# A change to a kernel

A Trainium2 kernel in raw Bass. Each change is traced through the code before it is run; then its result is given, and at the end why.

## The inputs

From the reference program:

~~~python
D_MODEL = 1024
BATCH = 1
SEQ = 256
DEPTH = 2
N_HEADS = 8
N_KV_HEADS = 2
HEAD_DIM = 64
GQA_GROUP = N_HEADS // N_KV_HEADS
ATTN_WIDTH = N_HEADS * HEAD_DIM
KV_WIDTH = N_KV_HEADS * HEAD_DIM
WINDOW = 128
BLOCK = 128
ROPE_THETA = 500000.0
ROT_DIM = HEAD_DIM // 4
POOL_SIZES = (2, 4, 8, 16)
POOL_WIDTH = D_MODEL // 2
POOL_GROUP = POOL_WIDTH // len(POOL_SIZES)
N_BRANCHES = 2
IN_WIDTH = ATTN_WIDTH + 2 * KV_WIDTH + POOL_WIDTH + N_BRANCHES * D_MODEL
D_FF = 2816
EPS = 1e-6
SSD_D_INNER = D_MODEL
SSD_HEADDIM = 64
SSD_HEADS = SSD_D_INNER // SSD_HEADDIM
SSD_GROUPS = 2
SSD_HPG = SSD_HEADS // SSD_GROUPS
SSD_STATE = 128
SSD_CONV = 4
SSD_CHUNK = 128
SSD_CONV_DIM = SSD_D_INNER + 2 * SSD_GROUPS * SSD_STATE
RET_HEADS = 4
RET_QK_DIM = 128
RET_HEAD_V = D_MODEL // RET_HEADS
RET_CHUNK = 128
ROPE_BASE = 10000.0
ATT_Q_HEADS = 16
ATT_KV_HEADS = 2
ATT_GROUP = ATT_Q_HEADS // ATT_KV_HEADS
ATT_HEAD_DIM = D_MODEL // ATT_Q_HEADS
ATT_BLOCK = 128
REL_BUCKETS = 32
def setup_inputs(seed=0):
    out = dict(first_inputs(seed))
    for name, value in second_inputs(seed + 1).items():
        if name != "x":
            out[name + "_2"] = value
    return out
def setup_inputs(seed=0):
    import zlib
    import numpy as np
    out = dict(_drawn_inputs(seed))
    spreads = {}
    factors = {'b_gate': 5.766, 'attn_sink': 8.0, 'attn_sinks_2': 6.973}
    for name, (base, spread) in spreads.items():
        noise = np.random.default_rng([zlib.crc32(name.encode()), seed]).standard_normal(out[name].shape)
        drawn = base * np.exp(spread * noise) if base else spread * noise
        out[name] = __import__('jax').numpy.asarray(drawn.astype(out[name].dtype))
    for name, factor in factors.items():
        out[name] = (out[name] * factor).astype(out[name].dtype)
    return out
~~~

## The kernel

This version passes the check below. Parts that the changes do not touch are left out, as marked.

~~~python
from contextlib import ExitStack
import numpy as np
import concourse.bass as bass
from concourse import mybir
ALU = mybir.AluOpType
ACT = mybir.ActivationFunctionType
AX = mybir.AxisListType
F32 = mybir.dt.float32
F32R = mybir.dt.float32r
ds = bass.ds
P = 128
EPS = 1e-6
# ... lines 13 to 32 left out
WORK = (
    [("pool", 2), ("mixp", 2), ("qkT", 3), ("scores00", 4), ("scores01", 4), ("probsT00", 4), ("probsT01", 4),
     ("turn_y", 4)],
    [("rqkT", 4), ("decay", 4), ("qkT", 5), ("scores00", 4), ("ret", 4), ("probsT00", 4), ("scores01", 4), ("turn_r", 4),
# ... lines 37 to 39 left out
SPLITS = (
    [("mixp", 2), ("turn_y", 4)],
    [("turn_r", 4), ("turn_s", 4), ("turn_y", 4)],
)
CHUNKS = (
    [("q", (0,)), ("kv", (1,)), ("p", (0,)), ("gate", (1, 0, 1)), ("pv0", (0,)), ("gate_b", (1,)), ("br_p", (1, 1)),
     ("br_a", (0, 1))],
    [("rqk", (0, 1)), ("akv", (0,)), ("aq", (1, 0)), ("rv", (1, 0)), ("rg", (1, 0)), ("gate_r", (1, 0)), ("pv0", (1,)),
     ("br_r", (0, 1)), ("gate_a0", (0,)), ("pv1", (1,)), ("gate_a1", (0,)), ("xbc", (1, 0, 1)), ("br_a", (0, 1)),
# ... lines 49 to 51 left out
def tables(depth):
# ... lines 53 to 67 left out
    for b in range(2):
        for l in range(depth):
            ends = [chunks.use((b, l, name), c) for name in (("br_s",) if b else ("br_a",)) for c in range(2)]
# ... lines 71 to 80 left out
def build(nc, a):
    depth, dm, d_ff = a["ffn1_w1"].shape
    kd = dm // P
# ... lines 84 to 101 left out
    with ExitStack() as ctx:
# ... lines 103 to 110 left out
        xt_hi = sb("xt_hi", [P, kd, 2 * P], F32R)
        xt_lo = sb("xt_lo", [P, kd, 2 * P], F32R)
        yt_hi = sb("yt_hi", [P, kd, 2 * P], F32R)
        yt_lo = sb("yt_lo", [P, kd, 2 * P], F32R)
        after = nc.alloc_sbuf_tensor_at("after", [P, 16, 2, P], F32, offset=nc.sbuf_base - 2 * kd * 2 * P * 4)
        ident = sb("ident", [P, P])
        field = sb("field", [P, 14400])
# ... lines 118 to 149 left out
        A = dict(
            gate=[view(0, 2, dm), view(2048, 2, dm)],
# ... lines 152 to 168 left out
        B = dict(q=view(11776, 2, dm), oT=view(11776, 4, 2 * P), k=view(13824, 2, P), v=view(14080, 2, P),
                 kk=view(2048, 2, 2, P), kT=view(3072, 2, 2 * P), qT=view(8192, 8, 2 * P), gate=view(9728, 2, dm), e=places)
        S = dict(rows=view(2048, 2, 1536), padded=view(5120, 12, 2 * P + 3), z=view(2048, 2, dm), cb=view(4096, 2, 3 * P),
                 conv=lambda t: view(11776 + 256 * t if t < 10 else 9216 + 256 * (t - 10), 2 * P),
                 skip=view(7168, 2, dm), xdt=view(5120, 2, dm), gate=view(9728, 2, dm), seg=view(11776, 6, 3 * P),
# ... lines 174 to 204 left out
        dve_step = sem("dve_step")
# ... lines 206 to 225 left out
        conv_ready = sem("conv_ready")
# ... lines 227 to 293 left out
        def gain(name):
            return {"f1": 0, "m": 8, "f2": 16, "s": 24, "ret": 32}[name]
# ... lines 296 to 512 left out
        def _(pe):
# ... lines 514 to 549 left out
            def first_chunk(stage, pos, out, early=lambda: None):
                for r in range(2):
                    for q in range(2):
                        slot, n = unit_count(pos + q)
                        pe.wait_ge(unit_split[slot], n + 1)
                        for t in range(4):
# ... lines 556 to 560 left out
                            last = product(xt_hi, xt_lo, kt, r, pos + q, t * 512, 512, out(r), kt == 0, kt == kd - 1)
                        last.then_inc(unit_used[slot], 1)
            def ffn(block, name, l):
# ... lines 564 to 567 left out
                def gate_up_rows(pos, j, q, r):
# ... lines 569 to 572 left out
                    for t in range(4):
                        kt = 4 * q + t
                        last = product(xt_hi, xt_lo, kt, r, pos + q, t * 512, 512, work[2 + r][:, :],
                                       kt == 0, kt == kd - 1)
# ... lines 577 to 588 left out
                def down_part(pos, r, c, k0, first=False, end=False):
                    slot, n = unit_count(pos)
                    for t in range(2):
                        last = product(yt_hi, yt_lo, k0 + t, r, pos, t * dm + c * half, half,
# ... lines 593 to 656 left out
            def project_out(block, l, pos):
                def rows(c, q, r, turn_name=None):
# ... lines 659 to 664 left out
                    for t in range(4):
# ... lines 666 to 668 left out
                        last = product(yt_hi, yt_lo, kt, r, u, t * 512, 512, acc[2 * r + c][:, :], kt == 0, kt == kd - 1)
# ... lines 670 to 724 left out
            def turn_mixed(block, l, c):
                turn(block, l, "turn_y", mixed2 if block else A["gate"][0], (2 * c, 2 * c + 1), lambda i: pe.wait_ge(
                    mixed_ready, events(block, l, (4, 4), 2 * c + 2)))
            def mixer1(l):
                m = first_unit[0, l, "m"]
                xt, yt = (xt_hi, xt_lo), (yt_hi, yt_lo)
                upper = (yt_hi[:, 4:8, :], yt_lo[:, 4:8, :])
                pair, _ = count("chunks", 0, l, "q")
                def rows(name, i, q, r):
                    part(0, l, name, i, q, m + {"gate": 5 + 2 * i, "gate_b": 11, "br_p": 13 + i, "br_a": 15 + i}[name] + q, r,
                         upper if name == "br_a" else yt if name == "br_p" else xt, units=1 if name[:2] == "br" else 2)
# ... lines 736 to 741 left out
                both("gate", 0, 0)
# ... lines 743 to 753 left out
                rows("gate", 0, 1, 0)
# ... lines 755 to 761 left out
                rows("gate", 0, 1, 1)
# ... lines 763 to 768 left out
                both("gate", 1, 0)
# ... lines 770 to 772 left out
                both("gate", 1, 1)
                scores(0, l, 0, 1, lambda hp: A["qT"][:, hp, :], lambda hp: A["qT"][:, 4 + hp // 2, :])
                both("gate", 2, 0)
                both("gate", 2, 1)
# ... lines 777 to 788 left out
                both("br_a", 0, 0)
                rows("br_a", 1, 0, 0)
                turn_mixed(0, l, 0)
                rows("br_a", 1, 0, 1)
                project_out(0, l, m + 17)
            def mixer2(l):
                m = first_unit[1, l, "m"]
                xt, yt = (xt_hi, xt_lo), (yt_hi, yt_lo)
# ... lines 797 to 829 left out
                transposed("qkT", B["q"], 8)
                both("rv", 1, 0, 12)
                pe.wait_ge(rows_ready, events(1, l, ROWS, 2))
                transposed("qkT", B["kk"].rearrange("p r g n -> p r (g n)"), 2, 4)
# ... lines 834 to 836 left out
                def attend(g, r):
                    scores(1, l, g, r, lambda hp: B["qT"][:, 4 * g + hp, :], lambda hp: B["kT"][:, g, :])
                def turn_probs(g, r):
                    probs_turned(1, l, g, r, B["e"])
                def gather(g, r):
                    values(1, l, g, r, B["e"], B["v"], lambda hp: g)
# ... lines 843 to 847 left out
                for i in range(4):
                    r, hp = divmod(i, 2)
                    bank, filled = fill(1, l, "ret", i)
# ... lines 851 to 867 left out
                turn(1, l, "turn_r", R["g"], range(4), lambda i: pe.wait_ge(ret_ready, l + 1))
                both("gate_r", 1, 1, 20)
                turn_probs(0, 1)
                both("br_r", 0, 0, 22, yt, "turn_r")
                gather(0, 1)
                attend(1, 0)
                both("br_r", 0, 1, 22, yt, "turn_r")
# ... lines 875 to 898 left out
                both("br_a", 0, 0, 36, yt)
# ... lines 900 to 904 left out
                both("br_a", 0, 1, 36, yt)
                turn_xbc((4, 5))
                chunk("br_a", 1, 38, yt)
# ... lines 908 to 979 left out
        def _(act):
# ... lines 981 to 989 left out
            def turn_hi(block, l, name, pairs, dst, k0, scale):
                for i in pairs:
                    bank, n = count("work", block, l, name, i)
                    act.wait_ge(work_filled[bank], n)
                    for t in range(2):
                        s = vec[:, scale[2 * i + t]:scale[2 * i + t] + 1] if isinstance(scale, list) else scale
                        last = nc.scalar.activation(dst[:, k0 + 2 * i + t, :], work[bank][:, t * 256:(t + 1) * 256],
                                                    ACT.Copy, scale=s)
                    last.then_inc(hi_turned, 1)
# ... lines 999 to 1017 left out
            def turn_hi_rows(stage, r, pairs):
                g = gain(stages[stage][2])
# ... lines 1020 to 1068 left out
            def ffn(block, name, l):
# ... lines 1070 to 1077 left out
                def hidden_halves(step):
                    act.wait_ge(hidden_turned, steps_before + (step + 1))
                    nc.scalar.copy(yt_hi[:, 0:2, :], work[0][:, :].rearrange("p (t n) -> p t n", t=2)) \
                        .then_inc(hidden_hi, 1)
                def hidden_row(r):
                    act.wait_ge(hidden_turned, steps_before + (steps + r))
                    nc.scalar.copy(yt_hi[:, 2:4, r * P:(r + 1) * P],
# ... lines 1085 to 1130 left out
            def gate(block, l, name, i, g, k):
# ... lines 1132 to 1152 left out
            def values_high(block, l, g):
                pair, _ = count("chunks", block, l, f"pv{g}")
                for c in range(2):
                    act.wait_ge(pv_done, events(block, l, [4 * n for n in PASSES], 4 * g + 2 + c + 1))
                    nc.scalar.copy(yt_hi[:, 4 + 2 * c:6 + 2 * c, :], acc[2 * pair + c][:, :].rearrange("p (t n) -> p t n", t=2)) \
# ... lines 1158 to 1164 left out
            def mixer1(l):
                m = first_unit[0, l, "m"]
                at = [m + 4]
                def through(u):
                    while at[0] <= m + u:
                        split(at[0])
                        at[0] += 1
# ... lines 1172 to 1176 left out
                                            (slice(P, 2 * P), lambda r: A["v"][:, r, :])])
                through(6)
                take(0, l, "p", 0, m + 4, [(slice(0, 512), lambda r: A["p"][:, r, :])])
                through(8)
                for i in range(2):
                    copy_bank(0, l, "pool", i, A["pooled"][:, 2 * i:2 * i + 2, :])
                through(9)
                turn_hi(0, l, "mixp", range(2), yt_hi, 0, [24 + t for t in range(4)])
                for i in range(3):
                    copy_bank(0, l, "qkT", i, A["qT"][:, 2 * i:2 * i + 2, :])
                through(10)
                gate(0, l, "gate", 0, A["gate"][0][:, :, 0:512], 0)
                through(11)
                softmax(0, l, 0, 0, A["e"])
                through(12)
                scale_probs(0, l, 0, 0, A["e"])
                gate(0, l, "gate", 1, A["gate"][0][:, :, 512:1024], 1)
                softmax(0, l, 0, 1, A["e"])
                copy_probs(0, l, 0, 0, A["e"])
                through(13)
                scale_probs(0, l, 0, 1, A["e"])
                gate(0, l, "gate", 2, A["gate"][1][:, :, 0:512], 2)
                through(15)
                copy_probs(0, l, 0, 1, A["e"])
                through(16)
                gate(0, l, "gate_b", 0, A["gate"][1][:, :, 512:1024], 3)
                values_high(0, l, 0)
                through(19)
                turn_hi(0, l, "turn_y", range(2), yt_hi, 0, 0.5)
                through(20)
                turn_hi(0, l, "turn_y", range(2, 4), yt_hi, 0, 0.5)
                through(22)
                enter(number[0, l, "f2"], "add")
            def mixer2(l):
                m = first_unit[1, l, "m"]
                at = [m + 4]
                def ahead(n):
                    for _ in range(n):
                        split(at[0])
                        at[0] += 1
                def through(u):
                    ahead(m + u + 1 - at[0])
                def rows(name, c, last, dst, func=ACT.Copy):
                    take(1, l, name, c, m + last, [(slice(0, 512), lambda r: dst[:, r, c * 512:(c + 1) * 512])], func)
                ahead(1)
                act.wait_ge(rs_ready, norm_count(1, l, "pre_m", 1))
                rows("rqk", 0, 1, R["qk"])
                through(5)
                rows("rqk", 1, 3, R["qk"])
                through(6)
                take(1, l, "akv", 0, m + 5, [(slice(0, P), lambda r: B["k"][:, r, :]),
                                             (slice(P, 2 * P), lambda r: B["v"][:, r, :]),
                                             (slice(2 * P, KV), lambda r: dt_x[:, r, :])])
                through(8)
                rows("aq", 0, 7, B["q"])
                through(10)
                rows("aq", 1, 9, B["q"])
                for i in range(4):
                    copy_bank(1, l, "rqkT", i, R["qT"][:, 2 * i:2 * i + 2, :])
                through(13)
                rows("rv", 0, 11, R["v"])
                for i in range(4):
                    copy_bank(1, l, "qkT", i, B["qT"][:, 2 * i:2 * i + 2, :])
                through(14)
                copy_bank(1, l, "qkT", 4, B["kT"])
                through(15)
                rows("rv", 1, 13, R["v"])
                through(16)
                softmax(1, l, 0, 0, B["e"])
                act.wait_ge(dt_abs_ready, l + 1)
                nc.scalar.activation(dt_e[:, :, :], dt_abs[:, :, :], ACT.Exp, scale=-1.0)
                nc.scalar.activation(a_exp, row[:, 16:32], ACT.Exp).then_inc(dt_exp_ready, 1)
                through(17)
                scale_probs(1, l, 0, 0, B["e"])
                rows("rg", 0, 15, R["g"], ACT.Silu)
                through(19)
                rows("rg", 1, 17, R["g"], ACT.Silu)
                copy_probs(1, l, 0, 0, B["e"])
                through(21)
                softmax(1, l, 0, 1, B["e"])
# ... lines 1257 to 1264 stand in the diff
                pair, n = count("chunks", 1, l, "pv0")
                for c in range(2):
                    act.wait_ge(pv_done, events(1, l, [4 * n for n in PASSES], 2 + c + 1))
                    nc.scalar.copy(B["oT"][:, 2 * c:2 * c + 2, :], acc[2 * pair + c][:, :].rearrange("p (t n) -> p t n", t=2)) \
                        .then_inc(chunk_read[pair], 1)
                through(25)
                softmax(1, l, 1, 0, B["e"])
                through(27)
                scale_probs(1, l, 1, 0, B["e"])
                softmax(1, l, 1, 1, B["e"])
                through(28)
                scale_probs(1, l, 1, 1, B["e"])
                through(29)
                copy_probs(1, l, 1, 0, B["e"])
                slot, n = used_count(m + 25)
                act.wait_ge(unit_used[slot], n)
                pair, n = chunk_count(1, l, "pv0")
                act.wait_ge(chunk_read[pair], n)
                nc.scalar.copy(yt_hi[:, 0:4, :], B["oT"]).then_inc(out_hi, 1)
                through(30)
                copy_probs(1, l, 1, 1, B["e"])
                gate(1, l, "gate_a0", 0, B["gate"][:, :, 0:512], 4)
                values_high(1, l, 1)
                through(32)
                gate(1, l, "gate_a1", 0, B["gate"][:, :, 512:1024], 6)
                through(34)
                rows("xbc", 0, 31, S["rows"])
                through(37)
                rows("xbc", 1, 33, S["rows"])
                through(39)
                rows("xbc", 2, 35, S["rows"])
                through(40)
                def take_xbc(i):
                    bank, n = count("work", 1, l, "xbcT", i)
                    act.wait_ge(work_filled[bank], n)
                    for t in range(2):
                        w = vec[:, 88 + 2 * i + t:89 + 2 * i + t]
                        nc.scalar.activation(S["conv"](2 * i + t), work[bank][:, t * 256:(t + 1) * 256], ACT.Copy, scale=w)
                    nc.scalar.copy(S["padded"][:, 2 * i:2 * i + 2, 3:2 * P + 3],
                                   work[bank][:, :].rearrange("p (t n) -> p t n", t=2)).then_inc(work_read[bank], 1)
                act.wait_ge(padded_ready, l + 1)
                for i in range(4):
                    take_xbc(i)
                through(41)
                for i in range(4, 6):
                    take_xbc(i)
                through(43)
                def conv_silu(g):
                    act.wait_ge(conv_ready, 3 * l + g + 1)
                    for t in range(4 * g, 4 * g + 4):
                        last = nc.scalar.activation(S["conv"](t), S["conv"](t), ACT.Silu, bias=vec[:, 40 + t:41 + t])
                    last.then_inc(xc_ready, 1)
                conv_silu(0)
                through(44)
                rows("z", 0, 41, S["z"], ACT.Silu)
                through(45)
                conv_silu(1)
                through(46)
                conv_silu(2)
                rows("z", 1, 43, S["z"], ACT.Silu)
                def decays(hds):
                    for hd in hds:
                        bank, n = count("work", 1, l, "seg", hd)
                        act.wait_ge(work_filled[bank], n)
                        if hd >= 6:
                            act.wait_ge(y_done, l * 16 + (hd - 5))
                        w = S["seg"][:, hd % 6, :]
                        sums = work[bank][:, 0:3 * P].rearrange("p (i q) -> p i q", i=3)
                        nc.scalar.activation(w.rearrange("p (i q) -> p i q", i=3)[:, 0:3:2, :], sums[:, 0:3:2, :], ACT.Exp)
                        nc.scalar.activation(w[:, P:2 * P], work[bank][:, P:2 * P], ACT.Exp, bias=rest[:, hd:hd + 1]) \
                            .then_inc(work_read[bank], 1)
                bank, n = count("work", 1, l, "acs")
                act.wait_ge(work_read[bank], n + 1)
                decays(range(0, 3))
                through(47)
                decays(range(3, 6))
                decays(range(6, 9))
                through(48)
                decays(range(9, 12))
                decays(range(12, 14))
                through(49)
                gate(1, l, "gate_s", 0, S["gate"][:, :, 0:512], 8)
# ... lines 1347 to 1349 left out
                turn_hi(1, l, "turn_s", range(4), yt_hi, 0, [gain("s") + t for t in range(kd)])
                squares(S["y"], 6, field[:, 2048:3072].bitcast(mybir.dt.bfloat16))
                through(51)
                gate(1, l, "gate_s", 1, S["gate"][:, :, 512:1024], 10)
                through(54)
                turn_hi(1, l, "turn_y", range(2), yt_hi, 0, 0.5)
                through(55)
                turn_hi(1, l, "turn_y", range(2, 4), yt_hi, 0, 0.5)
# ... lines 1358 to 1365 left out
        def _(dve):
# ... lines 1367 to 1381 left out
            def turn_lo(block, l, name, pairs, hi, lo, k0, scale):
                for i in pairs:
                    bank, _ = count("work", block, l, name, i)
                    dve.wait_ge(hi_turned, count("split", block, l, name, i)[1])
                    for t in range(2):
                        k = 2 * i + t
                        s = vec[:, scale[k]:scale[k] + 1] if isinstance(scale, list) else scale
                        last = nc.vector.scalar_tensor_tensor(
                            lo[:, k0 + k, :], work[bank][:, t * 256:(t + 1) * 256], s,
                            hi[:, k0 + k, :].bitcast(F32), ALU.mult, ALU.subtract)
                    last.then_inc(work_read[bank], 1)
            def turn_lo_rows(stage, r, pairs):
                g = gain(stages[stage][2])
# ... lines 1395 to 1485 left out
            def ffn(block, name, l):
# ... lines 1487 to 1490 left out
                def hidden_halves(step):
                    dve.wait_ge(hidden_hi, steps_before + (step + 1))
                    nc.vector.tensor_tensor(yt_lo[:, 0:2, :], work[0][:, :].rearrange("p (t n) -> p t n", t=2),
                                            yt_hi[:, 0:2, :].bitcast(F32), ALU.subtract).then_inc(hidden_split, 1)
                def hidden_row(r):
                    dve.wait_ge(hidden_hi, steps_before + (steps + r))
                    k = slice(r * P, (r + 1) * P)
                    nc.vector.tensor_tensor(yt_lo[:, 2:4, k], work[r][:, 0:2 * P].rearrange("p (t n) -> p t n", t=2),
                                            yt_hi[:, 2:4, k].bitcast(F32), ALU.subtract).then_inc(hidden_split, 1)
# ... lines 1500 to 1535 left out
            def settle():
                dve.wait_ge(dve_step, done[0])
# ... lines 1538 to 1550 left out
            def mask_scores(block, l, g, r, e, by_head, sink):
# ... lines 1552 to 1561 left out
                settle()
                mark(nc.vector.tensor_tensor(top[:, r, :], top[:, r, :], sink, ALU.max))
                settle()
                mark(nc.vector.tensor_scalar(minus_top[:, r, :], top[:, r, :], -1.0, None, ALU.mult))
                settle()
                nc.vector.tensor_tensor(sink_e[:, r, :], sink, top[:, r, :], ALU.subtract).then_inc(tops_ready, 1)
            def values_low(block, l, g):
                pair, _ = count("chunks", block, l, f"pv{g}")
                for c in range(2):
                    dve.wait_ge(out_hi, events(block, l, (2, 3), (block + c + 1)))
                    nc.vector.tensor_tensor(yt_lo[:, 4 + 2 * c:6 + 2 * c, :],
                                            acc[2 * pair + c][:, :].rearrange("p (t n) -> p t n", t=2),
                                            yt_hi[:, 4 + 2 * c:6 + 2 * c, :].bitcast(F32), ALU.subtract) \
                        .then_inc(chunk_read[pair], 1)
            def gated(block, l, name, c, pos, g, k, rows=range(2)):
                pair, _ = count("chunks", block, l, name, c)
                dve.wait_ge(gate_ready, events(block, l, GATES, k))
                for r in rows:
                    slot, n = used_count(pos, r)
                    dve.wait_ge(unit_used[slot], n)
                    gg = g[:, r, c * half:(c + 1) * half]
                    nc.vector.scalar_tensor_tensor(gg, gg, 1.0, acc[2 * pair + r][:, :], ALU.add, ALU.mult) \
                        .then_inc(chunk_read[pair], 1)
            def mixer1(l):
# ... lines 1586 to 1589 left out
                def through(u):
                    while at[0] <= m + u:
                        split(at[0])
                        at[0] += 1
# ... lines 1594 to 1607 left out
                settle()
                for r in range(2):
                    mark(nc.vector.tensor_tensor(heads[r][:, :, 0:16], part(r, 0), part(r, 1), ALU.add))
                settle()
# ... lines 1612 to 1615 left out
                turn_lo(0, l, "mixp", range(2), yt_hi, yt_lo, 0, [24 + t for t in range(4)])
                add_bias(0, l, "gate", 0, m + 6, A["gate"][0][:, :, 0:512], 0, 0)
# ... lines 1618 to 1622 left out
                add_bias(0, l, "gate", 1, m + 8, A["gate"][0][:, :, 512:1024], 0, 1)
                through(12)
                dve.wait_ge(bias_loaded[1], events(0, l, (16, 16), 16))
                add_bias(0, l, "gate", 2, m + 10, A["gate"][1][:, :, 0:512], 1, 0)
                through(13)
                through(14)
                add_bias(0, l, "gate_b", 0, m + 12, A["gate"][1][:, :, 512:1024], 1, 1)
                through(15)
                gated(0, l, "br_p", 0, m + 13, A["gate"][1], 6)
                values_low(0, l, 0)
                through(16)
                gated(0, l, "br_p", 1, m + 14, A["gate"][1], 8)
                through(18)
                for c in range(2):
                    for r in range(2):
                        gated(0, l, "br_a", c, m + 15 + c, A["gate"][0], 2 * c + 2, (r,))
                        pair, n = chunk_count(0, l, "br_a", c, r)
                        dve.wait_ge(chunk_read[pair], n)
                        g = [A["gate"][i][:, r, c * half:(c + 1) * half] for i in range(2)]
                        nc.vector.tensor_tensor(g[0], g[0], g[1], ALU.add).then_inc(mixed_ready, 1)
                    through(19 + c)
                    turn_lo(0, l, "turn_y", (2 * c, 2 * c + 1), yt_hi, yt_lo, 0, 0.5)
                through(22)
                enter(number[0, l, "f2"], "add", 1.0)
            def mixer2(l):
# ... lines 1648 to 1655 left out
                def through(u):
                    ahead(m + u + 1 - at[0])
                tt, stt, ts = nc.vector.tensor_tensor, nc.vector.scalar_tensor_tensor, nc.vector.tensor_scalar
                through(6)
                dve.wait_ge(blk_loaded, 48 * depth + 96)
                pair, n = chunk_count(1, l, "rqk", 1)
                dve.wait_ge(chunk_read[pair], n)
                pair, n = chunk_count(1, l, "rqk", 0)
                dve.wait_ge(chunk_read[pair], n)
                for r in range(2):
                    x = R["qk"][:, r, :].rearrange("p (h d) -> p h d", h=8)
                    a_, b_ = R["rope"]
                    wide = lambda i, c0, c1: rope2[:, r, i, c0:c1].unsqueeze(1).broadcast_to([P, 8, c1 - c0])
                    mark(tt(a_, x, wide(0, 0, P), ALU.mult))
                    mark(tt(b_[:, :, 0:64], x[:, :, 64:P], wide(1, 0, 64), ALU.mult))
                    mark(tt(b_[:, :, 64:P], x[:, :, 0:64], wide(1, 64, P), ALU.mult))
                    settle()
                    last = tt(x, a_, b_, ALU.add)
                    if not r:
                        mark(last)
                        settle()
                        through(8)
                last.then_inc(rows_ready, 1)
                through(9)
                pair, n = chunk_count(1, l, "akv")
                dve.wait_ge(chunk_read[pair], n)
                mark(tt(dt_x, dt_x, row[:, 0:16].unsqueeze(1).broadcast_to([P, 2, 16]), ALU.add))
                settle()
                stt(dt_abs, dt_x, -1.0, dt_x, ALU.mult, ALU.max).then_inc(dt_abs_ready, 1)
                through(11)
                bank, n = count("work", 1, l, "rqkT", 3)
                dve.wait_ge(work_filled[bank], n)
                place_k(B["kk"], lambda r: B["k"][:, r, :]).then_inc(rows_ready, 1)
                through(12)
                for i in range(4):
                    bank, n = count("work", 1, l, "decay", i)
                    dve.wait_ge(work_filled[bank], n)
                    tt(R["w"][:, i, 0:2 * P], work[bank][:, 0:2 * P], decay[:, i, :], ALU.mult)
                    tt(R["w"][:, i, 2 * P:3 * P], work[bank][:, 2 * P:3 * P], decay[:, i, 0:P], ALU.mult) \
                        .then_inc(work_read[bank], 1)
                through(15)
                def mask(g, r):
                    mask_scores(1, l, g, r, B["e"], lambda r, hs: rel_bias[:, 8 * g:8 * g + 8, (0 if r else P):2 * P][:, hs, :],
                                row[:, 48 + 8 * g:56 + 8 * g])
                mask(0, 0)
                through(17)
                for i in range(4):
                    bank, n = count("work", 1, l, "ret", i)
                    dve.wait_ge(work_filled[bank], n)
                    for s in range(2):
                        mark(nc.vector.bn_stats(bn[:, 2 * i + s, :], work[bank][:, s * 256:(s + 1) * 256]))
                settle()
                for i in range(8):
                    mark(nc.vector.bn_aggr(mv[:, i, :], bn[:, i, :]))
                settle()
                ts(ret_var, mv[:, :, 1], EPS, None, ALU.add).then_inc(ret_var_ready, 1)
                for i in range(4):
                    r, hp = divmod(i, 2)
                    bank, n = count("work", 1, l, "ret", i)
                    for s in range(2):
                        hd = 2 * hp + s
                        last = ts(R["v"][:, r, hd * 256:(hd + 1) * 256], work[bank][:, s * 256:(s + 1) * 256],
                                  mv[:, 2 * i + s, 0:1], None, ALU.subtract)
                    last.then_inc(work_read[bank], 1)
                through(19)
                for c in range(2):
                    pair, n = chunk_count(1, l, "rg", c)
                    dve.wait_ge(chunk_read[pair], n)
                dve.wait_ge(ret_rstd_ready, l + 1)
                for i in range(4):
                    bank, n = count("work", 1, l, "ret", i)
                    dve.wait_ge(work_read[bank], n + 1)
                for r in range(2):
                    for hd in range(4):
                        g = R["g"][:, r, hd * 256:(hd + 1) * 256]
                        last = stt(g, R["v"][:, r, hd * 256:(hd + 1) * 256], ret_rstd[:, 4 * r + hd:4 * r + hd + 1], g,
                                   ALU.mult, ALU.mult)
                last.then_inc(ret_ready, 1)
                through(20)
                mask(0, 1)
# ... lines 1736 to 1744 stand in the diff
                gated(1, l, "br_r", 0, m + 23, mixed2, 2)
                through(26)
                mask(1, 1)
                through(28)
                gated(1, l, "br_r", 1, m + 25, mixed2, 4)
                through(29)
                dve.wait_ge(bias_loaded[1], events(1, l, (16, 16), 16))
                add_bias(1, l, "gate_a0", 0, m + 27, B["gate"][:, :, 0:512], 1, 0)
# ... lines 1753 to 1760 stand in the diff
                through(35)
                dve.wait_ge(dt_exp_ready, l + 1)
                mark(ts(dt_z, dt_e, 2.0, None, ALU.add))
                settle()
                mark(nc.vector.reciprocal(dt_z, dt_z))
                settle()
                mark(tt(dt_z, dt_z, dt_e, ALU.mult))
                settle()
                mark(tt(dt_z2, dt_z, dt_z, ALU.mult))
                settle()
                mark(ts(dt_q, dt_z2, 1.0 / 17, None, ALU.mult))
                settle()
                for k in range(15, 1, -2):
                    mark(stt(dt_q, dt_q, 1.0 / k, dt_z2, ALU.add, ALU.mult))
                    settle()
                mark(stt(dt_q, dt_q, 1.0, dt_z, ALU.add, ALU.mult))
                settle()
                mark(ts(dt, dt_x, 0.0, None, ALU.max))
                settle()
                mark(stt(dt, dt_q, 2.0, dt, ALU.mult, ALU.add))
                settle()
                stt(da, dt, -1.0, a_exp.unsqueeze(1).broadcast_to([P, 2, 16]), ALU.mult, ALU.mult).then_inc(da_ready, 1)
                through(39)
                bank, n = count("work", 1, l, "acs")
                dve.wait_ge(work_filled[bank], n)
                nc.vector.tensor_copy(rest, work[bank][:, 0:16]).then_inc(work_read[bank], 1)
                dve.wait_ge(work_read[bank], n + 1)
                through(40)
                x, y = S["padded"], S["conv"]
                def convolve(g):
                    for i in (2 * g, 2 * g + 1):
                        bank, n = count("work", 1, l, "xbcT", i)
                        dve.wait_ge(work_read[bank], n + 1)
                    for tap in range(3):
                        for t in range(4 * g, 4 * g + 4):
                            w = vec[:, 52 + 12 * tap + t:53 + 12 * tap + t]
                            last = stt(y(t), x[:, t, tap:tap + 2 * P], w, y(t), ALU.mult, ALU.add)
                            if tap < 2 or t % 4 < 3:
                                mark(last)
                        if tap < 2:
# ... lines 1801 to 1807 stand in the diff
                    g = [x[:, :, c * half:(c + 1) * half] for x in (mixed2, B["gate"])]
# ... lines 1809 to 1816 stand in the diff
                mix_a(1)
                through(44)
                def rows_xs(c):
                    for r in range(2):
                        bank, n = count("work", 1, l, "xsT", 2 * c + r)
                        dve.wait_ge(work_filled[bank], n)
                        src = work[bank][:, :].rearrange("p (h d) -> p h d", h=8)
                        put = lambda k: S[k][:, r, c * 512:(c + 1) * 512].rearrange("p (h d) -> p h d", h=8)
# ... lines 1825 to 1830 stand in the diff
                through(46)
                for g in range(2):
                    bank, n = count("work", 1, l, "cb", g)
                    dve.wait_ge(work_filled[bank], n)
                    if not g:
                        dve.wait_ge(work_filled[count("work", 1, l, "cb", 1)[0]], count("work", 1, l, "cb", 1)[1])
                    tt(S["cb"][:, g, 0:2 * P], work[bank][:, 0:2 * P], causal[:, 0:2 * P], ALU.mult)
                    tt(S["cb"][:, g, 2 * P:3 * P], work[bank][:, 2 * P:3 * P], causal[:, 0:P], ALU.mult) \
                        .then_inc(work_read[bank], 1)
                def weights(hds):
                    for hd in hds:
                        bank, n = count("work", 1, l, "seg", hd)
                        dve.wait_ge(work_read[bank], n + 1)
                        w = S["seg"][:, hd % 6, :]
                        tt(w, w, S["cb"][:, hd // 8, :], ALU.mult).then_inc(seg_ready, 1)
                def skipped(g):
                    pair, _ = count("chunks", 1, l, "ys", g)
                    c = slice(g * 512, (g + 1) * 512)
                    dve.wait_ge(y_done, l * 16 + 8 * (g + 1))
                    for r in range(2):
                        tt(S["y"][:, r, c], acc[2 * pair + r][:, :], S["skip"][:, r, c], ALU.add) \
                            .then_inc(chunk_read[pair], 1)
                def outputs(g):
                    c = slice(g * 512, (g + 1) * 512)
                    pair, n = chunk_count(1, l, "ys", g)
                    dve.wait_ge(chunk_read[pair], n)
                    if not g:
                        for z in range(2):
                            pair, n = chunk_count(1, l, "z", z)
                            dve.wait_ge(chunk_read[pair], n)
                    for r in range(2):
                        last = tt(S["y"][:, r, c], S["y"][:, r, c], S["z"][:, r, c], ALU.mult)
                    last.then_inc(y_ready, 1)
                through(47)
                weights(range(0, 6))
                through(48)
                dve.wait_ge(bias_loaded[0], events(1, l, (16, 32), 32))
                add_bias(1, l, "gate_s", 0, m + 45, S["gate"][:, :, 0:512], 0, 0, (0,))
                weights(range(6, 8))
                add_bias(1, l, "gate_s", 0, m + 45, S["gate"][:, :, 0:512], 0, 0, (1,))
                skipped(0)
                weights(range(8, 11))
                through(49)
                outputs(0)
                weights(range(11, 16))
                skipped(1)
                outputs(1)
                through(50)
                turn_lo(1, l, "turn_s", range(4), yt_hi, yt_lo, 0, [gain("s") + t for t in range(kd)])
                dve.wait_ge(squared, squared_count(1, l, "s"))
                ts(ms[:, 2:4], sq[:, 6:8], EPS, None, ALU.add).then_inc(mean_ready, 1)
                add_bias(1, l, "gate_s", 1, m + 47, S["gate"][:, :, 512:1024], 0, 1)
                through(52)
                gs = S["gate"]
                dve.wait_ge(gate_ready, events(1, l, GATES, 12))
                mark(ts(gs, gs, 1.0, None, ALU.add))
                settle()
                dve.wait_ge(rs_ready, norm_count(1, l, "s"))
                for c in range(2):
                    pair, _ = count("chunks", 1, l, "br_s", c)
                    for r in range(2):
                        slot, n = used_count(m + 49 + 2 * c, r)
                        dve.wait_ge(unit_used[slot], n)
                        gg = gs[:, r, c * half:(c + 1) * half]
                        stt(gg, acc[2 * pair + r][:, :], rp[:, r:r + 1], gg, ALU.mult, ALU.mult) \
                            .then_inc(chunk_read[pair], 1)
                    pair, n = chunk_count(1, l, "br_s", c)
                    dve.wait_ge(chunk_read[pair], n)
                    for r in range(2):
                        g = [x[:, r, c * half:(c + 1) * half] for x in (mixed2, gs)]
                        tt(g[0], g[0], g[1], ALU.add).then_inc(mixed_ready, 1)
                    through(53 + c)
                    turn_lo(1, l, "turn_y", (2 * c, 2 * c + 1), yt_hi, yt_lo, 0, 0.5)
                through(57)
                enter(number[1, l, "f2"], "post", 1.0)
            enter(0)
            for block in range(2):
                for l in range(depth):
                    ffn(block, "f1", l)
                    (mixer2 if block else mixer1)(l)
# ... lines 1911 to 1975 left out
~~~

## The check

Each version is built for the chip and then run in the instruction-level simulator with its race detector on. The run must end, and the outputs must be finite and agree with the reference within bounds. A version can fail by a data race, a semaphore race, a deadlock, NaN or inf, wrong values, a read of memory that it has not written, or a refusal by the build. The simulator fills memory that was never written with NaN and refuses most reads of bytes that still belong to an earlier tile. The race detector takes semaphore waits and drains, with what follows from them, as order. Queue order serves between TensorE's matmuls and transposes, except in the row-tile case below; on another engine it does not order a compute instruction's write after an earlier compute instruction's read, whatever the distance. It also counts as data races, when nothing orders them, two engines on one PSUM bank and 32-partition quadrant, reads included; two matmuls from different row tiles of one tiling mode into one bank and quadrant; and two Pool instructions in which different Q7 cores both read or both write the same 16 partitions, the cores being counted from each operand's start partition. A wait on an engine's compute instruction covers its earlier compute instructions. Most reads of SBUF or PSUM bytes last written under another tensor's name are refused, padding included.

## Change 1, to the kernel above

~~~diff
--- before.py
+++ after.py
@@ -1257,8 +1257,8 @@
                 through(22)
                 gate(1, l, "gate_r", 0, mixed2[:, :, 0:512], 0)
                 scale_probs(1, l, 0, 1, B["e"])
+                turn_hi(1, l, "turn_r", range(4), yt_hi, 0, [gain("ret") + t for t in range(kd)])
                 through(23)
-                turn_hi(1, l, "turn_r", range(4), yt_hi, 0, [gain("ret") + t for t in range(kd)])
                 copy_probs(1, l, 0, 1, B["e"])
                 through(24)
                 gate(1, l, "gate_r", 1, mixed2[:, :, 512:1024], 1)
@@ -1736,9 +1736,10 @@
                 through(21)
                 dve.wait_ge(bias_loaded[0], events(1, l, (16, 32), 16))
                 add_bias(1, l, "gate_r", 0, m + 19, mixed2[:, :, 0:512], 0, 0)
-                through(23)
+                through(22)
                 turn_lo(1, l, "turn_r", range(4), yt_hi, yt_lo, 0, [gain("ret") + t for t in range(kd)])
                 add_bias(1, l, "gate_r", 1, m + 21, mixed2[:, :, 512:1024], 0, 1)
+                through(23)
                 through(24)
                 mask(1, 0)
                 through(25)
@@ -1753,8 +1754,8 @@
                 through(30)
                 dve.wait_ge(out_hi, events(1, l, (2, 3), 1))
                 tt(yt_lo[:, 0:4, :], B["oT"], yt_hi[:, 0:4, :].bitcast(F32), ALU.subtract).then_inc(out_split, 1)
+                values_low(1, l, 1)
                 through(31)
-                values_low(1, l, 1)
                 add_bias(1, l, "gate_a1", 0, m + 29, B["gate"][:, :, 512:1024], 1, 1)
                 through(33)
                 nc.vector.memset(S["padded"][:, :, 0:3], 0.0).then_inc(padded_ready, 1)
@@ -1801,7 +1802,6 @@
                             settle()
                     last.then_inc(conv_ready, 1)
                 def mix_a(c):
-                    gated(1, l, "br_a", c, m + 37 + 2 * c, B["gate"], 6 + 2 * c)
                     for name in ("br_r", "br_a"):
                         pair, n = chunk_count(1, l, name, c)
                         dve.wait_ge(chunk_read[pair], n)
@@ -1809,8 +1809,10 @@
                     mark(tt(g[0], g[0], g[1], ALU.add))
                 convolve(0)
                 through(41)
+                gated(1, l, "br_a", 0, m + 37, B["gate"], 6)
                 mix_a(0)
                 convolve(1)
+                gated(1, l, "br_a", 1, m + 39, B["gate"], 8)
                 through(42)
                 convolve(2)
                 through(43)
@@ -1825,6 +1827,8 @@
                         by = lambda v: v.unsqueeze(2).broadcast_to([P, 8, 64])
                         mark(tt(put("xdt"), src, by(dt[:, r, 8 * c:8 * c + 8]), ALU.mult))
                         tt(put("skip"), src, by(row[:, 32 + 8 * c:40 + 8 * c]), ALU.mult).then_inc(work_read[bank], 1)
+                settle()
+                dve.wait_ge(conv_ready, 3 * l + 3)
                 rows_xs(0)
                 through(45)
                 rows_xs(1)
~~~

### Trace

1. The hunks, in order.
 - a: ACT `turn_hi(1, l, "turn_r", ...)` moves ahead of `through(23)` (work banks of turn_r, yt_hi, `hi_turned`).
 - b: DVE `through(23)` becomes `through(22)`, and unit 23 is split after `turn_lo` and `add_bias("gate_r", 1)`.
 - c: DVE `values_low(1, l, 1)` moves ahead of `through(31)` (acc of pv1, yt_lo[4:8], `out_hi`, `chunk_read`).
 - d: `gated("br_a", c)` leaves `mix_a`. Call 0 runs just before `mix_a(0)`; call 1 runs after `convolve(1)`, ahead of `through(42)`.
 - e: `settle()` and `dve.wait_ge(conv_ready, 3 * l + 3)` are added before `rows_xs(0)`.

2. Hunk a: can ACT block on turn_r while PE needs unit 23? PE prints `turn(1, l, "turn_r", ...)`, `both("gate_r", 1, 1, 20)` (unit 21), `turn_probs(0, 1)`, then `both("br_r", 0, 0, 22, ...)` (unit 22). Unit 23 first matters at `both("br_r", 0, 1, 22, ...)`, after turn_r. ACT has already split units through 22, so PE reaches the turn. `scale_probs(1, l, 0, 1)` still precedes it, and `copy_probs` still follows.

3. Does `turn_hi` now overwrite yt_hi[0:8] while f1's down products read it? It waits `work_filled[bank]` for each turn_r bank, from PE transposes issued after those products. A wait on a compute instruction covers its engine's earlier compute instructions, so the write is ordered without split 23.

4. Hunk b: `turn_lo` waits `hi_turned`, which ACT raises after its unit 22 work, matching DVE's `through(22)`. `add_bias("gate_r", 1, m + 21)` needs PE to finish unit 21, already split. The unit counter survives: `ahead(m + u + 1 - at[0])` gives a range of one for `through(23)` and one for `through(24)`, so no unit is skipped or doubled. The yt_lo write is ordered behind PE through hi_turned.

5. Hunk c: does DVE wait for something that needs unit 31? `values_low` waits `out_hi` at events 2 and 3. ACT raises these in `values_high(1, l, 1)`, after `through(30)`, `copy_probs(1, 1)` and `gate("gate_a0")`. The gate's bias add precedes `through(30)` on DVE. `values_high` needs `pv_done`.
 Units: `add_bias("gate_a1", m + 29)` and `rows("xbc", 0, 31)` make unit 31 the last of xbc chunk 0. CHUNKS gives pv1 pair 1 and xbc `(1, 0, 1)`, so xbc 0 reuses pv1's pair and must follow `values_low` anyway. Unit 31 cannot be a prerequisite of pv1. The PE order of gather(1, 1) is left out, but the pairs decide this.

6. Do the yt_lo[4:8] writes in c meet br_r's reads? Chain: br_r on PE, pv1 on PE with `pv_done`, ACT copy with `out_hi`, DVE. Each link is a wait, and split 31 is not one of them.

7. Hunk d: call 0 sits exactly where `mix_a(0)` ran it. Call 1 (`m + 39`, k = 8) waits gate_ready from gate_a1, complete on ACT before `through(34)`, and unit 39's use. PE prints `both("br_a", 0, 1, 36, yt)`, `turn_xbc((4, 5))`, `chunk("br_a", 1, 38, yt)`. Units through 41 are split. ACT takes xbcT 0..3 after `through(40)`, before any conv_ready wait, and takes 4 and 5 after `through(41)`. Nothing there waits for DVE's convolve(2) or unit 42, so no cycle appears.

8. Bytes of call 1: B["gate"] is field 9728..11776. convolve(2) touches conv 8, 9 at 13824..14336, conv 10, 11 at 9216..9728, and padded 5120..8228. These are disjoint. `mix_a(1)` still waits chunk_read of br_a 1 before reading.

9. What did the old position also order? Formerly gated 1 followed convolve(2), so the chunk_read wait in `mix_a(1)` covered convolve(2)'s reads of padded. Now it does not, and `rows_xs(0)` writes xdt at 5120..7168 and skip at 7168..9216, over padded. DVE queue order does not protect a write after a read.
 Hunk e answers this: each convolve raises conv_ready once, three per layer, so 3l+3 (3 at l = 0, 6 at l = 1) is convolve(2)'s last instruction. All increments have been issued before the wait, so it cannot hang. The `settle()` covers the marked ones.

10. Other users of that lost cover: ACT's conv_silu(2) waits conv_ready 3l+3 itself. z rows write 2048..4096, outside convolve's operands. `cb` at 4096..4864 is also outside, and seg is written by ACT after conv_silu.

11. Forecast: a pass. The riskiest access is `rows_xs(0)` overwriting padded after convolve(2), closed by `dve.wait_ge(conv_ready, 3 * l + 3)`. The remaining risk lies in PE lines left out around pv1 and the split bodies.

Verdict before the run: it passes the check (chance of passing: 88 in 100).

### Result

The version passed the check. It also gave the right result on a Trainium2 chip.

## Why change 1 passed

A near version failed with a data race:

~~~text
RaceCondition: Single-core race (core 0)
WRITE(field) without proper synchronization with prior op READ(field) which is DVE instruction #897, but this WRITE is only synchronized with DVE instructions through #896.
[cut]
~~~

From that version to this one:

~~~diff
--- before.py
+++ after.py
@@ -1739,6 +1739,6 @@
                 through(22)
                 turn_lo(1, l, "turn_r", range(4), yt_hi, yt_lo, 0, [gain("ret") + t for t in range(kd)])
+                add_bias(1, l, "gate_r", 1, m + 21, mixed2[:, :, 512:1024], 0, 1)
                 through(23)
-                add_bias(1, l, "gate_r", 1, m + 21, mixed2[:, :, 512:1024], 0, 1)
                 through(24)
                 mask(1, 0)
@@ -1828,4 +1828,6 @@
                         mark(tt(put("xdt"), src, by(dt[:, r, 8 * c:8 * c + 8]), ALU.mult))
                         tt(put("skip"), src, by(row[:, 32 + 8 * c:40 + 8 * c]), ALU.mult).then_inc(work_read[bank], 1)
+                settle()
+                dve.wait_ge(conv_ready, 3 * l + 3)
                 rows_xs(0)
                 through(45)
~~~

The place most likely to break is `rows_xs(0)`. `S["padded"]` covers field 5120 to 8228 (12 × 259 words), while xdt covers 5120 to 7168 and skip 7168 to 9216. So `rows_xs` overwrites what `convolve(2)` reads.

Before the change, `gated` for br_a 1 ran after `convolve(2)`, and the `chunk_read` wait in `mix_a(1)` covered those reads. With it moved ahead of `convolve(2)`, that wait covers nothing of it. The last instruction of `convolve(2)`, tap 2 of t = 11, is unmarked (`if tap < 2 or t % 4 < 3`), and `dve.wait_ge(conv_ready, 3 * l + 3)` waits for exactly that instruction. The marked add of `mix_a(1)` comes after it, and a wait on an engine's compute instruction covers its earlier compute instructions, so the added `settle()` covers it too.

The near version lacks both added lines. Its message reports a write to `field` after a read by DVE #897, ordered only through #896. The pair is not named. Among the printed lines, the last wait that covers any of `convolve(2)` is the `settle()` after its tap 1, so #897 is likely the first instruction of its tap 2, t = 8, reading 7194 to 7450. The first overlapping write is then skip for r = 0, which covers 7168 to 7680. The other differing hunk, `add_bias` beside `through(23)`, removes no wait.

The deciding rule comes from the check's statement: outside TensorE, queue order does not order a compute instruction's write after an earlier compute instruction's read. Whether the near version would go wrong on a chip was not run.

The trace in hindsight. Step 9 decided it: it saw that moving `gated` takes `convolve(2)` out of the `chunk_read` wait's cover, and that `conv_ready` at 3l+3 (3, then 6) restores it. The near version's message supports this. Recounted: padded to 8228, xdt to 7168, skip to 9216, gate 9728 to 11776, and cb to 4864 all agree. Steps 5 and 7 partly rested on left-out PE lines; the pass settles in the simulator that no cycle appears there, and the chip run gave the right result.

To carry over. When an instruction with a semaphore increment is moved ahead of other work on the Vector engine, list which earlier reads its wait used to cover, and check that any later overwrite of those bytes comes behind a wait on the last such reader or on a later compute instruction of that engine, or behind an explicit drain, counting readers that carry no step mark.
